# A change to a kernel

A Trainium2 kernel in raw Bass. Each change is traced through the code before it is run; then its result is given, and at the end why.

## The inputs

From the reference program:

~~~python
D_MODEL = 1024
BATCH = 1
SEQ = 256
DEPTH = 1
GRID_W = 64
CTX_LEN = 256
NH_M = 4
DQK_M = D_MODEL // 8
DV_M = D_MODEL // 4
MLSTM_CHUNK = 128
NH_D = 8
DH_D = D_MODEL // 16
Q_BLOCK = 128
ROPE_BASE = 10000.0
N_EXPERTS = 32
TOP_K = 4
D_FF = D_MODEL
SWIGLU_LIMIT = 7.0
SWIGLU_ALPHA = 1.702
EXPERT_BLOCK = 128
NORM_EPS = 1e-6
SPLIT_SIZES = (NH_M * DQK_M, NH_M * DQK_M, NH_M * DV_M, 4 * NH_M, NH_M * DV_M,
               NH_D * 2 * DH_D, NH_D * 2 * DH_D, NH_D * 2 * DH_D, D_MODEL, D_MODEL)
IN_COLS = sum(SPLIT_SIZES)
DEPTH_2 = 2
N_META = 16
BLOCK = 128
PAD = BLOCK - N_META
D_RNN = D_MODEL
LRU_BLOCKS = 8
LRU_BS = D_RNN // LRU_BLOCKS
LRU_C = 8.0
CONV_A = 4
N_Q_HEADS = 16
N_KV_HEADS = 2
HEAD_DIM = 64
Q_PER_KV = N_Q_HEADS // N_KV_HEADS
WINDOW = 128
Q_DIM = N_Q_HEADS * HEAD_DIM
KV_DIM = N_KV_HEADS * HEAD_DIM
EVEN_IN = 2 * D_RNN + Q_DIM + 2 * KV_DIM
EVEN_MIX = D_RNN + Q_DIM
D_SSM = 2 * D_MODEL
SSD_HEADDIM = 64
SSD_HEADS = D_SSM // SSD_HEADDIM
def setup_inputs(seed=0):
    out = dict(first_inputs(seed))
    for name, value in second_inputs(seed + 1).items():
        if name != "x":
            out[name + "_2"] = value
    return out
def setup_inputs(seed=0):
    import zlib
    import numpy as np
    out = dict(_drawn_inputs(seed))
    spreads = {}
    factors = {'mlstm_norm_g': 15.088,
     'diff_norm_g': 9.536,
     'router_b': 3.156,
     'exp_b1': 8.0,
     'exp_b2': 37.553,
     'l0_lru_b_a_2': 40.372,
     'l0_lru_b_x_2': 8.0,
     'l0_ffn_conv_b_2': 5.439,
     'l1_ssm_conv_b_2': 7.747,
     'l1_ffn_conv_b_2': 8.0,
     'norm2_g': 2.673}
    for name, (base, spread) in spreads.items():
        noise = np.random.default_rng([zlib.crc32(name.encode()), seed]).standard_normal(out[name].shape)
        drawn = base * np.exp(spread * noise) if base else spread * noise
        out[name] = jnp.asarray(drawn.astype(out[name].dtype))
    for name, factor in factors.items():
        out[name] = (out[name] * factor).astype(out[name].dtype)
    return out
~~~

## The kernel

This version passes the check below. Parts that the changes do not touch are left out, as marked.

~~~python
import math
from contextlib import ExitStack
import concourse.bass as bass
from concourse import mybir
import numpy as np
F32 = mybir.dt.float32
I32 = mybir.dt.int32
U32 = mybir.dt.uint32
ALU = mybir.AluOpType
ACT = mybir.ActivationFunctionType
AX_X = mybir.AxisListType.X
P = 128
D = 1024
KT = D // P
T = 256
TT = T // P
EPS = 1e-6
NH_M, DV_M = 4, 256
NH_D, DH_D = 8, 64
LAM_INIT = 0.8 - 0.6 * math.exp(-0.3 * 0)
GRID_W, ROPE_BASE = 64, 10000.0
NE, TOPK, FF = 32, 4, 1024
# ... lines 23 to 33 left out
ITEMS, STARTS = [], []
# ... lines 35 to 55 left out
ROW_BANKS = (2, 3, 6)
META = 16
L = META + T
HEADS2, HD = 16, 64
# ... lines 60 to 62 left out
DS = 2 * D
ST = DS // P
SH, SG = 32, 8
# ... lines 66 to 72 stand in the diff
NL = 2
def layout(items):
    at, out = 0, {}
# ... lines 76 to 79 left out
PARAM, NPARAM = layout([
# ... lines 81 to 83 left out
    ("lru_lam", 8), ("sinks", HEADS2), ("f0_pre", 8), ("f0_post", 8), ("f0_cw", 3 * 44), ("f0_cb", 44),
    ("l1_pre", 8), ("l1_post", 8), ("ssm_cw", 4 * CT), ("ssm_cb", CT), ("dt_bias", 1), ("a_log", 1),
    ("d_skip", ST), ("gnorm", ST), ("f1_pre", 8), ("f1_post", 8), ("f1_cw", 3 * 44), ("f1_cb", 44)])
# ... lines 87 to 93 stand in the diff
    def put(name, value):
        at, n = CONST[name]
        out[:, at:at + n] = np.asarray(value, np.float32).reshape(-1, n)
# ... lines 97 to 128 left out
    pen = np.full((P, 3, L), PEN_OFF)
    for i, (t0, n) in enumerate(TOK):
# ... lines 131 to 135 left out
        pen[:n, i] = np.where(band, -dist, np.where(meta, -np.minimum(dist, P), PEN_OFF))
    put("pen", np.concatenate([pen[:, i, :t0 + n] for i, (t0, n) in enumerate(TOK)], axis=1))
    strip = np.zeros((P, STRIP))
# ... lines 139 to 144 stand in the diff
    a = np.asarray(a, np.float32).reshape(-1, P)
# ... lines 146 to 148 left out
    def put(name, value):
        at, n = PARAM[name]
        out[:, at:at + n] = np.asarray(value).reshape(-1, n)
# ... lines 152 to 191 left out
    kt = k // P // parts
# ... lines 193 to 198 left out
def lay_out(i):
# ... lines 200 to 227 left out
    for n in (0, 1):
        out[f"w_up{n}"] = units(interleave(i[f"l{n}_ffn_w_up_2"]))
# ... lines 230 to 236 stand in the diff
        self.eng, self.sem, self.n = eng, sem, 0
# ... lines 238 to 243 left out
        self.eng, self.sem, self.i, self.per, self.n = eng, sem, i, per, 0
# ... lines 245 to 253 left out
def program(nc, dram, out):
    with ExitStack() as ctx:
        def sb(name, shape, dt=F32):
            return ctx.enter_context(nc.sbuf_tensor(name, shape, dt))
        sems = {}
        def sem(name):
            if name not in sems:
                sems[name] = ctx.enter_context(nc.semaphore(name))
            return sems[name]
# ... lines 263 to 268 left out
        small = sb("small", [P, 512])
        bank = ctx.enter_context(nc.psum_tensor("bank", [P, 8, 512], F32))
# ... lines 271 to 273 left out
        def take(*shape, at=None):
            n = int(np.prod(shape))
            a = Place.at if at is None else at
            if at is None:
                Place.at += n
            Place.top = max(Place.top, a + n)
            assert a + n <= ARENA, (a + n, ARENA)
            v = arena[:, a:a + n]
            if len(shape) == 2:
                v = v.rearrange("p (a b) -> p a b", a=shape[0])
            if len(shape) == 3:
                v = v.rearrange("p (a b c) -> p a b c", a=shape[0], b=shape[1])
            return v
        def prm(name, a=0, n=1):
            at = PARAM[name][0] + a
            return par[:, at:at + n]
        def cst(name, a=0, n=None):
            at, size = CONST[name]
            return con[:, at + a:at + a + (size if n is None else n)]
        ident, ones = cst("ident"), cst("ones")
        stream = []
        for name, first, last in (("w_ada", 0, KT), ("w_proj", 0, 24), ("w_ada", KT, 3 * KT), ("w_merge", 0, 16),
                                  ("w_out", 0, 4)):
# ... lines 297 to 344 left out
        def tile_out(eng, at, last_in_unit):
            if last_in_unit:
                at.unit += 1
                eng.wait_ge(sem("unit_used"), at.unit)
            else:
                at.tile += 1
                eng.wait_ge(sem("tile_done"), at.tile)
            b = at.out % NL
            at.out += 1
            return bank[:, 6 + b, :], sem(f"bank_read{b}")
        def tile_skip(at, last_in_unit):
            if last_in_unit:
                at.unit += 1
            else:
                at.tile += 1
            at.out += 1
        def project(pe, at, n_units, rhs, n):
            for _ in range(n_units):
                s = slot_filled(pe, at)
                for c in range(2):
                    o = out_bank(pe, at)
                    for k in range(KT):
                        mm = pe.matmul(o[:, 0:n], ring[:, s, k * 256 + c * P:k * 256 + (c + 1) * P], rhs(k),
                                       start=(k == 0), stop=(k == KT - 1))
                    mm.then_inc(sem("tile_done") if c == 0 else sem("unit_used"), 1)
                at.unit += 1
        def project_tokens(pe, at, n_units, lhs, tiles):
            for _ in range(n_units):
                s = slot_filled(pe, at)
                for t in range(tiles):
                    o = out_bank(pe, at)
                    for k in range(KT):
                        mm = pe.matmul(o[:, 0:256], lhs(k, t), ring[:, s, k * 256:(k + 1) * 256],
# ... lines 378 to 393 stand in the diff
                act.activation(dst(k), src(k), ACT.Square).then_inc(sem("squares"), 1)
        def norm_sums(pe, at, sq, n, tiles=KT):
            for k in range(tiles):
                pe.wait_ge(sem("squares"), at.norm + k + 1)
# ... lines 398 to 400 left out
        def norm_root(act, at, dst, n, width):
            at.norm += 1
            act.wait_ge(sem("norm_sum"), at.norm)
            act.activation(dst, bank[:, NB_NORM, 0:n], ACT.Sqrt, bias=cst("eps"), scale=1.0 / width)\
               .then_inc(sem("norm_root"), 1)
        def norm_inverse(dve, at, chain, rs):
            at.norm += 1
            dve.wait_ge(sem("norm_root"), at.norm)
            chain(dve.reciprocal(rs, rs))
        def phase(eng, n):
            eng.drain().then_inc(sem("phase"), 1)
            eng.wait_ge(sem("phase"), 4 * n)
# ... lines 413 to 435 left out
        mrow = take(2, 2 * T)
# ... lines 437 to 446 left out
        gt1 = sb("gt1", [P, 4, 16])
# ... lines 448 to 479 left out
        Place.at = 30720
# ... lines 481 to 504 left out
        Place.at = 0
# ... lines 506 to 509 left out
        second = Place.at
# ... lines 511 to 524 left out
        Place.at = second
# ... lines 526 to 529 left out
        Place.at = second
        zs = take(ST, L)
        xb = take(CT, L)
        xt = take(3, DS)
        dtr = take(L)
        csr = take(L)
        dt1 = take(L)
# ... lines 537 to 549 stand in the diff
        ssk = sb("ssk", [P, 2, 3])
        lru1 = sb("lru1", [P, KT])
        lru2 = sb("lru2", [P, KT])
        lru3 = sb("lru3", [P, KT])
# ... lines 554 to 559 stand in the diff
        wdt = sb("wdt", [P, KT, SH])
        block = ctx.enter_context(nc.Block())
        @block.sync
        def _(sp):
# ... lines 564 to 579 left out
                    sp.wait_ge(sem("phase"), 4 * 4)
# ... lines 581 to 608 left out
            sp.wait_ge(sem("phase"), 4 * LAST_PHASE)
# ... lines 610 to 612 left out
        def _(act):
# ... lines 614 to 626 left out
            for k in range(KT):
                act.activation(sq.rearrange("p a (b c) -> p (a b) c", c=512)[:, k, 0:T], xT[:, k, :], ACT.Square)
                act.activation(sq.rearrange("p a (b c) -> p (a b) c", c=512)[:, k, T:2 * T], ctxT[:, k, :],
                               ACT.Square).then_inc(sem("squares"), 1)
# ... lines 631 to 633 left out
            act.activation(ada[:, 0, :], bank[:, 6, :], ACT.Copy).then_inc(sem("ada_copied"), 1)
# ... lines 635 to 640 left out
            def copy_tiles(n_units, dst, width, func=ACT.Copy):
                for n in range(2 * n_units):
                    o, free = tile_out(act, at, n % 2 == 1)
                    act.activation(dst(n), o[:, 0:width], func).then_inc(free, 1)
            def copy_tokens(n_units, dst):
                for n in range(n_units):
                    for t in range(4):
                        o, free = tile_out(act, at, t == 3)
# ... lines 649 to 668 stand in the diff
                act.wait_ge(sem("arg_ready"), i + 1)
# ... lines 670 to 672 left out
                act.activation(emt[:, i % 2, :], bank[:, 2 + i % 2, T:2 * T], ACT.Exp).then_inc(sem("decay_ready"), 1)
            decay(0)
            for i in range(8):
# ... lines 676 to 678 left out
                act.activation(dabs, bank[:, 5, 0:T], ACT.Abs).then_inc(sem("dabs_ready"), 1)
            at.unit += 2 * KT
            phase(act, 1)
            act.activation(ada[:, :, :], bank[:, 6:8, :], ACT.Copy).then_inc(sem("ada_copied"), 1)
            norm_squares(act, lambda k: aout[:, k, :], lambda k: sq8[:, k, :])
            act.wait_ge(sem("head_sums"), 1)
            act.activation(rs8[:, 0:4, :], bank[:, 0:2, :].rearrange("p a (b c) -> p (a b) c", c=T), ACT.Sqrt,
                           bias=cst("eps"), scale=1.0 / DV_M).then_inc(sem("head_root"), 1)
            phase(act, 2)
            act.wait_ge(sem("lambda_step"), 2)
            act.activation(lamc[:, 2:4], bank[:, 4, 0:2], ACT.Exp).then_inc(sem("lambda_step"), 1)
# ... lines 690 to 712 left out
                           bias=cst("eps"), scale=1.0 / (2 * DH_D)).then_inc(sem("head_root"), 1)
# ... lines 714 to 832 left out
            def result_tiles(parts):
                for k in range(KT):
                    for _ in range(parts - 1):
                        at.unit += 1
                    o, free = tile_out(act, at, True)
                    act.activation(sqb[:, k, :], o[:, 0:L], ACT.Square).then_inc(sem("squares"), 1)
                    act.activation(ym[:, k, :], o[:, 0:L], ACT.Copy).then_inc(free, 1)
                norm_root(act, at, rsb, L, D)
            def ffn():
                pre_norm()
                for j in range(FT):
                    if j >= 2:
                        act.wait_ge(sem("ffn_conv"), at.ffn + j - 1)
                    for c in range(2):
                        o, free = tile_out(act, at, c == 1)
                        act.activation(up[:, j % 2, c, 2:], o[:, 0:L], ACT.Copy).then_inc(free, 1)
                    if j >= 1:
                        ffn_gelu(j - 1)
                ffn_gelu(FT - 1)
                at.ffn += FT
# ... lines 853 to 888 left out
            def swa_out(i):
# ... lines 890 to 895 left out
                if i % 2 == 1:
                    act.wait_ge(sem("swa_pv"), i + 1)
                    act.activation(mix[:, 8 + i // 2, :], bank[:, 7, 0:L], ACT.Copy).then_inc(sem("swa_result"), 1)
            for i in range(HEADS2):
                if i == 8:
                    act.wait_ge(sem("lru_ratio"), 8)
                    act.activation(th[:, :, :], th[:, :, :], ACT.Sqrt, scale=2.0).then_inc(sem("lru_root"), 1)
                act.wait_ge(sem("swa_negmax"), i + 1)
                b = i % 2
                for t, (t0, n) in enumerate(TOK):
                    s = sc[0:n, i % 3, SC[t]:SC[t] + t0 + n]
                    act.activation(s, s, ACT.Exp, bias=snm[0:n, b, t:t + 1],
                                   scale=HD ** -0.5, accum_out=sden[0:n, b, t:t + 1])
                act.activation(ssk[:, b, :], snm[:, b, :], ACT.Exp, bias=prm("sinks", i)).then_inc(sem("swa_exp"), 1)
# ... lines 910 to 915 left out
            ffn()
            result_tiles(2)
# ... lines 918 to 926 stand in the diff
            for n in range(CT):
                o, free = tile_out(act, at, n % 2 == 1)
                if n >= 4:
                    act.wait_ge(sem("ssm_conv"), n - 3)
                act.activation(xp[:, n % 4, 3:], o[:, 0:L], ACT.Copy).then_inc(free, 1)
                if n >= 2:
# ... lines 933 to 974 stand in the diff
            chain = Chain(dve, sem("dve_chain"))
# ... lines 976 to 978 left out
            def modulation(g, b):
# ... lines 980 to 982 left out
                bias = prm("ada_b", 16 * g, 16).rearrange("p (q c) -> p q c", q=4)
# ... lines 984 to 991 left out
            for k in range(KT):
                dve.scalar_tensor_tensor(out=u[:, k, lat], in0=xT[:, k, :], scalar=A1[:, 0, k:k + 1],
# ... lines 994 to 1011 stand in the diff
                    seg = slice(a0, a0 + T) if d == 0 else slice(a0 + T - 1, a0 - 1 if a0 else None, -1)
# ... lines 1013 to 1018 left out
            for d in range(2):
                for part in (1, 0):
                    a0 = part * T
                    seg = slice(a0, a0 + T) if d == 0 else slice(a0 + T - 1, a0 - 1 if a0 else None, -1)
                    prev = (2 * T - 1) if d == 0 else T
                    chain(dve.tensor_tensor_scan(out=mrow[0:4, d, seg], data0=arow[0:4, d, seg],
                                                 data1=arow[0:4, d, seg],
                                                 initial=0.0 if part else mrow[0:4, d, prev:prev + 1],
# ... lines 1027 to 1033 stand in the diff
                for c in range(4):
# ... lines 1035 to 1048 left out
            def divide(i):
# ... lines 1050 to 1056 left out
                ins.then_inc(sem("m_fin"), 1)
# ... lines 1058 to 1064 stand in the diff
                    decay_args(i + 1)
# ... lines 1066 to 1165 left out
            dve.tensor_scalar(perm[0:2 * NE, :], cst("ranks")[0:2 * NE, :], rank[0:2 * NE, :], None, ALU.is_equal)\
# ... lines 1167 to 1173 left out
            chain(dve.tensor_tensor(over[0:1, :], bank[0:1, 7, 2 * NE:3 * NE], cst("caps")[0:1, :], ALU.subtract))
# ... lines 1175 to 1251 left out
                dve.tensor_scalar(over[:, :], cst("caps"), -2.0 * GROUP, None, ALU.add).then_inc(sem("more_start"), 1)
# ... lines 1253 to 1304 left out
            def post_norm(g):
                norm_inverse(dve, at, chain, rsb)
                for k in range(KT):
                    ins = dve.scalar_tensor_tensor(out=ym[:, k, :], in0=ym[:, k, :], scalar=prm(g, k), in1=rsb,
                                                   op0=ALU.mult, op1=ALU.mult)
                chain(ins)
                chain(dve.tensor_tensor(hT[:, :, :], hT[:, :, :], ym[:, :, :], ALU.add))
            def conv(dst, src, w, b, taps, last):
                chain(dve.tensor_scalar(dst, src[:, 0:L], w(0), b, ALU.mult, ALU.add))
                for k in range(1, taps):
                    ins = dve.scalar_tensor_tensor(out=dst, in0=src[:, k:k + L], scalar=w(k), in1=dst,
                                                   op0=ALU.mult, op1=ALU.add)
                    if k < taps - 1 or last is None:
                        chain(ins)
                    else:
                        ins.then_inc(last, 1)
# ... lines 1321 to 1365 left out
                    ins = dve.scalar_tensor_tensor(out=sc[0:n, i % 3, a:a + w], in0=cst("pen", a, w)[0:n, :],
                                                   scalar=cst("slope", i, 1)[0:n, :],
                                                   in1=bank[0:n, 2 * (i % 3) + part, 0:w], op0=ALU.mult, op1=ALU.add)
# ... lines 1369 to 1413 left out
            post_norm("f0_post")
            phase(dve, 13)
# ... lines 1416 to 1430 stand in the diff
            dve.wait_ge(sem("dt_step"), 3)
            log1p(dve, chain, dt1[0:SH, :], dt2[0:SH, :], dt3[0:SH, :])
            chain(dve.scalar_tensor_tensor(out=dtr[0:SH, :], in0=dtr[0:SH, :], scalar=0.0, in1=dt1[0:SH, :],
                                           op0=ALU.max, op1=ALU.add))
            chain(dve.tensor_scalar(dt1[0:SH, :], dtr[0:SH, :], acl[0:SH, 0:1], -1.0, ALU.mult, ALU.mult))
# ... lines 1436 to 1502 stand in the diff
                phase(pool, n)
            pool.dma_start(b1r[0:NE, :], dram["b1rows"]).then_inc(sem("b1_loaded"), 16)
# ... lines 1505 to 1511 stand in the diff
            at = Count()
# ... lines 1513 to 1540 left out
            for t in range(4):
# ... lines 1542 to 1566 stand in the diff
            pe.wait_ge(sem("bank_read1"), at.out // 2)
# ... lines 1568 to 1605 left out
                pe.wait_ge(sem("squares"), at.norm + k + 1)
# ... lines 1607 to 1645 left out
                pe.wait_ge(sem("squares"), at.norm + k + 1)
# ... lines 1647 to 1866 left out
            def post_norm():
                norm_sums(pe, at, lambda k: sqb[:, k, :], L)
            def ffn():
                pre_norm()
                project(pe, at, FT, ub_k, L)
                at.ffn += FT
                pe.wait_ge(sem("ffn_act"), at.ffn)
                project_deep(pe, at, 2, FT // 2, lambda k: actF[:, k, :], L)
                post_norm()
# ... lines 1876 to 1920 left out
            for i in range(HEADS2):
# ... lines 1922 to 1926 left out
                for c, (s0, m) in enumerate(TOK):
                    for t in range(c, 3):
                        t0, n = TOK[t]
# ... lines 1930 to 1939 left out
            ffn()
# ... lines 1941 to 2006 stand in the diff
    chain(dve.tensor_tensor(s, s, e, ALU.mult))
# ... lines 2008 to 2010 left out
        chain(dve.scalar_tensor_tensor(out=q, in0=q, scalar=1.0 / n, in1=e, op0=ALU.add, op1=ALU.mult))
    chain(dve.scalar_tensor_tensor(out=q, in0=q, scalar=1.0, in1=s, op0=ALU.add, op1=ALU.mult))
# ... lines 2013 to 2025 left out
~~~

## The check

Each version is built for the chip and then run in the instruction-level simulator with its race detector on. The run must end, and the outputs must be finite and agree with the reference within bounds. A version can fail by a data race, a semaphore race, a deadlock, NaN or inf, wrong values, a read of memory that it has not written, or a refusal by the build. The simulator fills memory that was never written with NaN and refuses most reads of bytes that still belong to an earlier tile.

## Change 1, to the kernel above

~~~diff
--- before.py
+++ after.py
@@ -66,7 +66,7 @@
 CT = 32
 LRU_C = 8.0
 TOK = [(0, 128), (128, 128), (256, 16)]
-SEG = [0, 272, 416]
+SEG = [144, 0, 416]
 STRIP = 432
 R = 6
 UW = 2048
@@ -87,7 +87,7 @@
 CONST, NCONST = layout([
     ("ident", P), ("ones", P), ("before", P), ("perm", P), ("mask", 2 * 512), ("cos", T), ("sin", T),
     ("slot", GROUP * max(CAPACITY)), ("iota", 2 * NE), ("tie", NE), ("tie_col", 1), ("half", 1), ("expert", 1),
-    ("ranks", 2 * NE), ("caps", NE), ("slope", HEADS2), ("pen", 3 * P + L), ("causal", STRIP), ("eps", 1)])
+    ("ranks", 2 * NE), ("caps", NE), ("slope", HEADS2), ("pen", 3 * P + L), ("causal", STRIP), ("gsel", 2 * SG - 1), ("eps", 1)])
 PEN_OFF = -1.0e30
 def constants():
     out = np.zeros((P, NCONST), np.float32)
@@ -139,6 +139,7 @@
     for i, (t0, n) in enumerate(TOK):
         strip[:, SEG[i]:SEG[i] + L - t0] = (p + t0) <= np.arange(t0, L)[None, :]
     put("causal", strip)
+    put("gsel", np.arange(2 * SG - 1)[None, :] == SG - 1)
     put("eps", np.full((P, 1), EPS))
     return out
 def columns(a):
@@ -230,7 +231,8 @@
         out[f"w_down{n}"] = deep_units(i[f"l{n}_ffn_w_down_2"], 2)
     return {name: np.ascontiguousarray(a) for name, a in out.items()}
 ARENA = 31744
-LAST_PHASE = 20
+LAST_PHASE = 17
+DECAYS = 6
 MERGE0 = (48, 40, 64)
 class Chain:
     def __init__(self, eng, sem):
@@ -378,16 +380,20 @@
                                        start=(k == 0), stop=(k == KT - 1))
                     mm.then_inc(sem("tile_done") if t < tiles - 1 else sem("unit_used"), 1)
                 at.unit += 1
-        def project_deep(pe, at, parts, kt, rhs, n, outs=KT):
-            for _ in range(outs):
+        def project_deep(pe, at, parts, kt, rhs, n, outs=KT, first=None):
+            for out in range(outs):
                 o = out_bank(pe, at)
                 for part in range(parts):
                     s = slot_filled(pe, at)
                     for k in range(kt):
+                        if out == 0 and first is not None:
+                            first(part * kt + k)
                         mm = pe.matmul(o[:, 0:n], ring[:, s, k * P:(k + 1) * P], rhs(part * kt + k),
                                        start=(part == 0 and k == 0), stop=(part == parts - 1 and k == kt - 1))
                     mm.then_inc(sem("unit_used"), 1)
                     at.unit += 1
+        def x_turns(u):
+            return (2 * u - 2, 2 * u - 1) if 1 <= u <= 6 else ()
         NB_NORM = 5
         def norm_squares(act, src, dst, tiles=KT):
             for k in range(tiles):
@@ -537,13 +543,15 @@
         dt2 = take(L)
         dt3 = take(L)
         strips = Place.at
-        cbm = take(2, STRIP)
-        dec = take(2, STRIP)
-        wts = take(2, STRIP)
+        cbm = take(2, SEG[2])
+        dec = take(DECAYS, SEG[2])
+        dec3 = take(SH, META)
+        cbm3 = take(SG, META)
         xp = take(4, L + 3, at=strips)
         xv = take(4, L, at=strips + 4 * (L + 3))
-        sq16 = take(ST, L, at=second + ST * L)
-        rs16 = take(SG, L, at=second + 2 * ST * L)
+        assert strips + 4 * (2 * L + 3) <= strips + (2 + DECAYS) * SEG[2]
+        diag = small[:, :].rearrange("p (h t) -> p h t", h=SH)
+        rs8g = dt1
         smx = sb("smx", [P, 2, 3])
         snm = sb("snm", [P, 2, 3])
         sden = sb("sden", [P, 2, 3])
@@ -554,6 +562,7 @@
         nlru = sb("nlru", [P, KT])
         dtc = sb("dtc", [P, 3, SH])
         csc = sb("csc", [P, 3, SH])
+        csp = sb("csp", [P, 2, SH])
         acl = sb("acl", [P, 2])
         wg = sb("wg", [P, KT, 16])
         wr = sb("wr", [P, KT, NE])
@@ -649,20 +658,20 @@
                         act.activation(dst[:, t, n * 256:(n + 1) * 256], o[:, 0:256], ACT.Copy).then_inc(free, 1)
             copy_tiles(2, lambda n: qm[:, n, :], T)
             copy_tiles(2, lambda n: km[:, n, :], 2 * T)
-            act.wait_ge(sem("gates_biased"), 1)
+            act.wait_ge(sem("gate_step"), 2)
             chain(act.activation(gt1[:, :, :], gtok[:, :, :], ACT.Abs))
-            act.activation(gt1[:, :, :], gt1[:, :, :], ACT.Exp, scale=-1.0).then_inc(sem("gate_exp"), 1)
+            act.activation(gt1[:, :, :], gt1[:, :, :], ACT.Exp, scale=-1.0).then_inc(sem("gate_step"), 1)
             copy_tokens(4, vm)
-            act.wait_ge(sem("gates_turned"), 1)
+            act.wait_ge(sem("gate_step"), 5)
             for d in range(2):
                 for kind in range(2):
                     ins = act.activation(grow[0:4, d, kind, :], bank[0:4, 2 * d + kind, :], ACT.Copy)
-            ins.then_inc(sem("grow_ready"), 1)
+            ins.then_inc(sem("gate_step"), 1)
             copy_tiles(4, lambda n: og[:, n, :], T, ACT.Sigmoid)
             copy_tiles(4, lambda n: qd[:, n, :], T)
-            act.wait_ge(sem("acol_turned"), 1)
+            act.wait_ge(sem("gate_step"), 8)
             act.activation(acol[:, :, :, :], bank[:, 4, 0:32].rearrange("p (a b c) -> p a b c", a=2, b=4),
-                           ACT.Copy).then_inc(sem("acol_ready"), 1)
+                           ACT.Copy).then_inc(sem("gate_step"), 1)
             copy_tiles(4, lambda n: kd[:, n, :], 2 * T)
             copy_tokens(4, vd)
             def decay(i):
@@ -918,9 +927,22 @@
             phase(act, 13)
             phase(act, 14)
             pre_norm()
+            act.wait_ge(sem("dt_step"), 2)
+            act.activation(acl[0:SH, 0:1], prm("a_log")[0:SH, :], ACT.Exp)
+            chain(act.activation(dt1[0:SH, :], dtr[0:SH, :], ACT.Abs))
+            act.activation(dt1[0:SH, :], dt1[0:SH, :], ACT.Exp, scale=-1.0).then_inc(sem("dt_step"), 1)
             for n in range(ST):
                 o, free = tile_out(act, at, n % 2 == 1)
                 act.activation(zs[:, n, :], o[:, 0:L], ACT.Silu).then_inc(free, 1)
+            act.wait_ge(sem("dt_step"), 6)
+            for c, (t0, n) in enumerate(TOK):
+                act.activation(csc[0:n, c, :], bank[0:n, 2, c * 64:c * 64 + SH], ACT.Copy, scale=-1.0)
+                if c < 2:
+                    act.activation(csp[:, 1 - c, :], bank[:, 2, c * 64:c * 64 + SH], ACT.Copy)
+                ins = act.activation(dtc[0:n, c, :], bank[0:n, 2, c * 64 + SH:c * 64 + 2 * SH], ACT.Copy)
+            ins.then_inc(sem("dt_step"), 1)
+            act.wait_ge(sem("dt_step"), 8)
+            act.activation(dec3[0:META, :, :], dec3[0:META, :, :], ACT.Exp).then_inc(sem("dt_step"), 1)
             def conv_silu(n):
                 act.wait_ge(sem("ssm_conv"), n + 1)
                 act.activation(xb[:, n, :], xv[:, n % 4, :], ACT.Silu).then_inc(sem("ssm_silu"), 1)
@@ -933,42 +955,31 @@
                     conv_silu(n - 2)
             conv_silu(CT - 2)
             conv_silu(CT - 1)
-            act.wait_ge(sem("dt_step"), 2)
-            act.activation(acl[0:SH, 0:1], prm("a_log")[0:SH, :], ACT.Exp)
-            chain(act.activation(dt1[0:SH, :], dtr[0:SH, :], ACT.Abs))
-            act.activation(dt1[0:SH, :], dt1[0:SH, :], ACT.Exp, scale=-1.0).then_inc(sem("dt_step"), 1)
             phase(act, 15)
-            for b in range(8):
-                t = b // 4
-                act.wait_ge(sem("x_turned"), b + 1)
-                act.activation(xt[:, t, (b % 4) * 512:(b % 4 + 1) * 512], bank[:, b % 2, :], ACT.Copy)\
-                   .then_inc(sem("x_turn_read"), 1)
-            for b in range(8, 12):
-                act.wait_ge(sem("x_turned"), b + 1)
-                act.activation(xt[0:META, 2, (b % 4) * 512:(b % 4 + 1) * 512], bank[0:META, b % 2, :], ACT.Copy)\
-                   .then_inc(sem("x_turn_read"), 1)
-            act.wait_ge(sem("dt_turned"), 1)
-            for c, (t0, n) in enumerate(TOK):
-                act.activation(csc[0:n, c, :], bank[0:n, 2, c * 64:c * 64 + SH], ACT.Copy, scale=-1.0)
-                act.activation(dtc[0:n, c, :], bank[0:n, 2, c * 64 + SH:c * 64 + 2 * SH], ACT.Copy)
+            def ssm_square(n):
+                act.wait_ge(sem("ssm_gated"), n + 1)
+                act.activation(xb[:, n, :], zs[:, n, :], ACT.Square).then_inc(sem("squares"), 1)
+            for h in range(SH):
+                if h >= DECAYS:
+                    act.wait_ge(sem("ssm_y"), (h - DECAYS) // 2 + 1)
+                act.wait_ge(sem("ssm_clamped"), h + 1)
+                d = dec[:, h % DECAYS, :]
+                act.activation(d[:, 0:144], d[:, 0:144], ACT.Exp, bias=csc[:, 1, h:h + 1])
+                act.activation(d[:, 144:288], d[:, 144:288], ACT.Exp, bias=csc[:, 0, h:h + 1])
+                act.activation(d[:, 288:416], bank[:, ROW_BANKS[h % 3], 288:416], ACT.Exp, bias=csc[:, 0, h:h + 1])\
+                   .then_inc(sem("ssm_decay"), 1)
+                if h % 2 == 1 and h >= 7:
+                    ssm_square((h - 7) // 2)
+            for n in range(ST - 3, ST):
+                ssm_square(n)
+            act.wait_ge(sem("group_step"), 1)
+            act.activation(rs8g[0:SG, :], bank[0:SG, 1, 0:L], ACT.Sqrt, bias=cst("eps")[0:SG, :], scale=1.0 / (DS // SG))\
+               .then_inc(sem("group_step"), 1)
+            result_tiles(1)
             phase(act, 16)
-            for h in range(SH):
-                act.wait_ge(sem("ssm_args"), h + 1)
-                act.activation(dec[:, h % 2, 0:SEG[2]], dec[:, h % 2, 0:SEG[2]], ACT.Exp)
-                act.activation(dec[0:META, h % 2, SEG[2]:], dec[0:META, h % 2, SEG[2]:], ACT.Exp)\
-                   .then_inc(sem("ssm_decay"), 1)
-            phase(act, 17)
-            norm_squares(act, lambda k: zs[:, k, :], lambda k: sq16[:, k, :], ST)
-            for g in range(SG):
-                act.wait_ge(sem("group_sums"), g + 1)
-                act.activation(rs16[:, g, :], bank[:, g, 0:L], ACT.Sqrt, bias=cst("eps"), scale=1.0 / (DS // SG))\
-                   .then_inc(sem("group_root"), 1)
-            phase(act, 18)
-            result_tiles(1)
-            phase(act, 19)
             ffn()
             result_tiles(2)
-            phase(act, 20)
+            phase(act, 17)
         @block.vector
         def _(dve):
             at = Count()
@@ -994,18 +1005,18 @@
                                          in1=rs[:, lat], op0=ALU.mult, op1=ALU.mult)
                 dve.scalar_tensor_tensor(out=u[:, k, T:2 * T], in0=ctxT[:, k, :], scalar=A1[:, 1, k:k + 1],
                                          in1=rs[:, T:2 * T], op0=ALU.mult, op1=ALU.mult).then_inc(sem("u_scaled"), 1)
-            dve.wait_ge(sem("gates_done"), 1)
+            dve.wait_ge(sem("gate_step"), 1)
             for t in range(4):
                 ins = dve.tensor_tensor(gtok[:, t, :], bank[:, 4, t * 16:(t + 1) * 16], prm("gate_b", 0, 16), ALU.add)
-            ins.then_inc(sem("gates_biased"), 1)
-            dve.wait_ge(sem("gate_exp"), 1)
+            ins.then_inc(sem("gate_step"), 1)
+            dve.wait_ge(sem("gate_step"), 3)
             log1p(dve, chain, gt1[:, :, :], gt2[:, :, :], gt3[:, :, :])
             for d in range(2):
                 chain(dve.scalar_tensor_tensor(out=gtok[:, :, 8 * d + 4:8 * d + 8], in0=gtok[:, :, 8 * d + 4:8 * d + 8],
                                                scalar=0.0, in1=gt1[:, :, 8 * d + 4:8 * d + 8],
                                                op0=ALU.min, op1=ALU.subtract))
-            dve.memset(mrow[0:4, :, :], 0.0).then_inc(sem("logf_ready"), 1)
-            dve.wait_ge(sem("grow_ready"), 1)
+            dve.memset(mrow[0:4, :, :], 0.0).then_inc(sem("gate_step"), 1)
+            dve.wait_ge(sem("gate_step"), 6)
             for d in range(2):
                 for part, init in ((1, None), (0, T)):
                     a0 = part * T
@@ -1027,7 +1038,7 @@
                                                  op0=ALU.max, op1=ALU.max))
             chain(dve.tensor_scalar(crow[0:4, :, 0, :], mrow[0:4, :, 0:T], -1.0, None, ALU.mult))
             dve.tensor_tensor(crow[0:4, :, 1, :], crow[0:4, :, 0, :], brow[0:4, :, 0:T], ALU.subtract)\
-               .then_inc(sem("rows_ready"), 1)
+               .then_inc(sem("gate_step"), 1)
             def decay_args(i):
                 h, d = i // 2, i % 2
                 dve.wait_ge(sem("m_rows"), i + 1)
@@ -1058,7 +1069,7 @@
                 dve.wait_ge(sem("m_fin"), i + 1)
                 if d == 1:
                     chain(dve.tensor_tensor(aout[:, 2 * h:2 * h + 2, :], aout[:, 2 * h:2 * h + 2, :], tmp, ALU.add))
-            dve.wait_ge(sem("acol_ready"), 1)
+            dve.wait_ge(sem("gate_step"), 9)
             decay_args(0)
             for i in range(8):
                 if i < 7:
@@ -1416,15 +1427,6 @@
             chain(dve.memset(xp[:, :, 0:3], 0.0))
             phase(dve, 14)
             pre_norm("l1_pre")
-            for n in range(ST):
-                tile_skip(at, n % 2 == 1)
-            for n in range(CT):
-                o, free = tile_out(dve, at, n % 2 == 1)
-                dve.wait_ge(free, (at.out + 1) // NL)
-                if n >= 4:
-                    dve.wait_ge(sem("ssm_silu"), n - 3)
-                conv(xv[:, n % 4, :], xp[:, n % 4, :], lambda k: prm("ssm_cw", k * CT + n), prm("ssm_cb", n), 4,
-                     sem("ssm_conv"))
             dve.wait_ge(sem("dt_step"), 1)
             dve.tensor_scalar(dtr[0:SH, :], bank[0:SH, 4, 0:L], prm("dt_bias")[0:SH, :], None, ALU.add)\
                .then_inc(sem("dt_step"), 1)
@@ -1436,67 +1438,89 @@
             chain(dve.memset(dt2[0:SH, :], 0.0))
             chain(dve.tensor_tensor_scan(out=csr[0:SH, :], data0=dt1[0:SH, :], data1=dt2[0:SH, :], initial=0.0,
                                          op0=ALU.add, op1=ALU.add))
+            dve.tensor_tensor(diag[0:SH, :, :], csr[0:SH, T:L].unsqueeze(1).to_broadcast([SH, SH, META]),
+                              ident[0:SH, 0:SH].unsqueeze(2).to_broadcast([SH, SH, META]), ALU.mult)\
+               .then_inc(sem("dt_step"), 1)
+            dve.wait_ge(sem("dt_step"), 7)
+            chain(dve.tensor_tensor(dec3[0:META, :, :], bank[0:META, 3, :].rearrange("p (h t) -> p h t", h=SH),
+                                    csc[0:META, 2, :].unsqueeze(2).to_broadcast([META, SH, META]), ALU.add))
+            dve.tensor_scalar(dec3[0:META, :, :], dec3[0:META, :, :], 0.0, None, ALU.min).then_inc(sem("dt_step"), 1)
+            def read_x(i):
+                cb, c = i // 3, i % 3
+                n = TOK[c][1]
+                dve.wait_ge(sem("x_turned"), i + 1)
+                dve.tensor_tensor(xt[0:n, c, cb * 512:(cb + 1) * 512].rearrange("p (h d) -> p h d", d=HD),
+                                  bank[0:n, i % 2, :].rearrange("p (h d) -> p h d", d=HD),
+                                  dtc[0:n, c, 8 * cb:8 * cb + 8].unsqueeze(2).to_broadcast([n, 8, HD]), ALU.mult)\
+                   .then_inc(sem("x_turn_read"), 1)
+            for n in range(ST):
+                tile_skip(at, n % 2 == 1)
+            for n in range(CT):
+                o, free = tile_out(dve, at, n % 2 == 1)
+                dve.wait_ge(free, (at.out + 1) // NL)
+                if n >= 4:
+                    dve.wait_ge(sem("ssm_silu"), n - 3)
+                conv(xv[:, n % 4, :], xp[:, n % 4, :], lambda k: prm("ssm_cw", k * CT + n), prm("ssm_cb", n), 4,
+                     sem("ssm_conv"))
+                if n >= ST and n % 2 == 1:
+                    for i in x_turns((n - ST) // 2):
+                        read_x(i)
             phase(dve, 15)
-            phase(dve, 16)
-            def ssm_args(h):
+            dve.wait_ge(sem("ssm_cb"), 1)
+            chain(dve.tensor_tensor(cbm3[0:META, :, :], bank[0:META, 6, 0:SG * META].rearrange("p (g t) -> p g t", g=SG),
+                                    cst("causal", SEG[2], META)[0:META, :].unsqueeze(1).to_broadcast([META, SG, META]), ALU.mult))
+            dve.wait_ge(sem("dt_step"), 9)
+            dve.tensor_tensor(dec3[0:META, :, :].rearrange("p (g j) t -> p g j t", g=SG),
+                              dec3[0:META, :, :].rearrange("p (g j) t -> p g j t", g=SG),
+                              cbm3[0:META, :, :].unsqueeze(2).to_broadcast([META, SG, SH // SG, META]), ALU.mult)\
+               .then_inc(sem("cb_read"), 1)
+            def ssm_clamp(h):
+                dve.wait_ge(sem("ssm_rows"), h + 1)
+                if h >= DECAYS:
+                    dve.wait_ge(sem("ssm_y"), (h - DECAYS) // 2 + 1)
+                dve.tensor_tensor(dec[:, h % DECAYS, 0:288].rearrange("p (a b) -> p a b", a=2),
+                                  bank[:, ROW_BANKS[h % 3], 0:288].rearrange("p (a b) -> p a b", a=2),
+                                  csp[:, :, h:h + 1].to_broadcast([P, 2, 144]), ALU.min).then_inc(sem("ssm_clamped"), 1)
+            def ssm_weights(h):
+                g = h // 4
                 if h % 4 == 0:
-                    g = h // 4
-                    dve.wait_ge(sem("ssm_cb"), g + 1)
-                    m = cst("causal")
-                    dve.tensor_tensor(cbm[:, g % 2, 0:SEG[2]], bank[:, g % 2, 0:SEG[2]], m[:, 0:SEG[2]], ALU.mult)
-                    dve.tensor_tensor(cbm[0:META, g % 2, SEG[2]:], bank[0:META, g % 2, SEG[2]:STRIP],
-                                      m[0:META, SEG[2]:STRIP], ALU.mult).then_inc(sem("cb_read"), 1)
-                dve.wait_ge(sem("ssm_rows"), h + 1)
-                if h >= 2:
-                    dve.wait_ge(sem("ssm_weights"), h - 1)
-                for c, (t0, n) in enumerate(TOK):
-                    ins = dve.tensor_scalar(dec[0:n, h % 2, SEG[c]:SEG[c] + L - t0],
-                                            bank[0:n, ROW_BANKS[h % 3], SEG[c]:SEG[c] + L - t0],
-                                            csc[0:n, c, h:h + 1], 0.0, ALU.add, ALU.min)
-                ins.then_inc(sem("ssm_args"), 1)
-            def ssm_weights(h):
+                    dve.wait_ge(sem("ssm_cb"), g + 2)
+                    dve.tensor_tensor(cbm[:, g % 2, :], bank[:, 0, 0:SEG[2]], cst("causal", 0, SEG[2]), ALU.mult)\
+                       .then_inc(sem("cb_read"), 1)
                 dve.wait_ge(sem("ssm_decay"), h + 1)
-                dve.wait_ge(sem("cb_read"), h // 4 + 1)
-                if h >= 2:
-                    dve.wait_ge(sem("ssm_y"), h - 1)
-                for c, (t0, n) in enumerate(TOK):
-                    seg = slice(SEG[c], SEG[c] + L - t0)
-                    ins = dve.scalar_tensor_tensor(out=wts[0:n, h % 2, seg], in0=dec[0:n, h % 2, seg],
-                                                   scalar=dtc[0:n, c, h:h + 1], in1=cbm[0:n, (h // 4) % 2, seg],
-                                                   op0=ALU.mult, op1=ALU.mult)
-                ins.then_inc(sem("ssm_weights"), 1)
+                dve.wait_ge(sem("cb_read"), g + 2)
+                dve.tensor_tensor(dec[:, h % DECAYS, :], dec[:, h % DECAYS, :], cbm[:, g % 2, :], ALU.mult)\
+                   .then_inc(sem("ssm_weights"), 1)
             def ssm_result(n):
-                dve.wait_ge(sem("ssm_y"), 2 * n + 2)
+                dve.wait_ge(sem("ssm_y"), n + 1)
                 dve.scalar_tensor_tensor(out=xb[:, n, :], in0=xb[:, n, :], scalar=prm("d_skip", n),
                                          in1=bank[:, 4 + n % 2, 0:L], op0=ALU.mult, op1=ALU.add)\
                    .then_inc(sem("ssm_y_read"), 1)
-                dve.wait_ge(sem("ssm_y_read"), n + 1)
-                chain(dve.tensor_tensor(zs[:, n, :], zs[:, n, :], xb[:, n, :], ALU.mult))
-            ssm_args(0)
+            ssm_clamp(0)
+            ssm_clamp(1)
             for h in range(SH):
-                if h < SH - 1:
-                    ssm_args(h + 1)
+                if h + 2 < SH:
+                    ssm_clamp(h + 2)
                 ssm_weights(h)
-                if h % 2 == 0 and h >= 2:
-                    ssm_result(h // 2 - 1)
-            ssm_result(SH // 2 - 1)
-            phase(dve, 17)
-            for g in range(SG):
-                dve.wait_ge(sem("group_root"), g + 1)
-                chain(dve.reciprocal(rs16[:, g, :], rs16[:, g, :]))
-                for n in (2 * g, 2 * g + 1):
-                    chain(dve.scalar_tensor_tensor(out=zs[:, n, :], in0=zs[:, n, :], scalar=prm("gnorm", n),
-                                                   in1=rs16[:, g, :], op0=ALU.mult, op1=ALU.mult))
-            phase(dve, 18)
+                if h % 2 == 1 and h >= 3:
+                    ssm_result((h - 3) // 2)
+            ssm_result(ST - 1)
+            dve.wait_ge(sem("group_step"), 2)
+            dve.reciprocal(rs8g[0:SG, :], rs8g[0:SG, :]).then_inc(sem("group_step"), 1)
+            for n in range(ST):
+                g = n // 2
+                dve.wait_ge(sem("group_spread"), g + 1)
+                dve.scalar_tensor_tensor(out=zs[:, n, :], in0=zs[:, n, :], scalar=prm("gnorm", n),
+                                         in1=bank[:, g % 6, 0:L], op0=ALU.mult, op1=ALU.mult).then_inc(sem("zs_ready"), 1)
             for k in range(KT):
                 tile_skip(at, True)
             post_norm("l1_post")
-            phase(dve, 19)
+            phase(dve, 16)
             ffn(1)
             at.unit += 2 * KT
             at.out += KT
             post_norm("f1_post")
-            phase(dve, 20)
+            phase(dve, 17)
         @block.gpsimd
         def _(pool):
             for n in range(1, 5):
@@ -1505,7 +1529,12 @@
             pool.dma_start(b2r[0:NE, :], dram["b2rows"]).then_inc(sem("b2_loaded"), 16)
             phase(pool, 5)
             pool.memset(ys[:, :, :], 0.0).then_inc(sem("ys_cleared"), 1)
-            for n in range(6, LAST_PHASE + 1):
+            for n in range(6, 16):
+                phase(pool, n)
+            for n in range(ST):
+                pool.wait_ge(sem("ssm_y_read"), n + 1)
+                pool.tensor_tensor(zs[:, n, :], zs[:, n, :], xb[:, n, :], ALU.mult).then_inc(sem("ssm_gated"), 1)
+            for n in range(16, LAST_PHASE + 1):
                 phase(pool, n)
         @block.tensor
         def _(pe):
@@ -1542,25 +1571,25 @@
                 for k in range(KT):
                     mm = pe.matmul(bank[:, 4, t * 16:(t + 1) * 16], u_tok(k, t), wg[:, k, :],
                                    start=(k == 0), stop=(k == KT - 1))
-            mm.then_inc(sem("gates_done"), 1)
+            mm.then_inc(sem("gate_step"), 1)
             project(pe, at, 2, u_lat, T)
             project(pe, at, 2, u_all, 2 * T)
             project_tokens(pe, at, 4, u_tok, 4)
-            pe.wait_ge(sem("logf_ready"), 1)
+            pe.wait_ge(sem("gate_step"), 4)
             for d in range(2):
                 for kind in range(2):
                     for t in range(4):
                         c = 8 * d + 4 * kind
                         mm = pe.transpose(bank[0:4, 2 * d + kind, t * P:(t + 1) * P], gtok[:, t, c:c + 4], ident)
-            mm.then_inc(sem("gates_turned"), 1)
+            mm.then_inc(sem("gate_step"), 1)
             project(pe, at, 4, u_lat, T)
             project(pe, at, 4, u_lat, T)
-            pe.wait_ge(sem("rows_ready"), 1)
+            pe.wait_ge(sem("gate_step"), 7)
             for d in range(2):
                 for c in range(4):
                     mm = pe.transpose(bank[:, 4, (4 * d + c) * 4:(4 * d + c) * 4 + 4],
                                       arow[0:4, d, c * P:(c + 1) * P], cst("ident")[0:4, 0:4])
-            mm.then_inc(sem("acol_turned"), 1)
+            mm.then_inc(sem("gate_step"), 1)
             project(pe, at, 4, u_all, 2 * T)
             project_tokens(pe, at, 4, u_tok, 4)
             pe.wait_ge(sem("bank_read0"), at.out // 2)
@@ -1941,66 +1970,96 @@
             phase(pe, 13)
             phase(pe, 14)
             pre_norm()
-            project(pe, at, 24, ub_k, L)
             for k in range(KT):
                 mm = pe.matmul(bank[0:SH, 4, 0:L], wdt[:, k, :], ub[:, k, :], start=(k == 0), stop=(k == KT - 1))
             mm.then_inc(sem("dt_step"), 1)
-            phase(pe, 15)
-            for b in range(12):
-                t0, n = TOK[b // 4]
-                if b >= 2:
-                    pe.wait_ge(sem("x_turn_read"), b - 1)
-                for c in range(4):
-                    mm = pe.transpose(bank[0:n, b % 2, c * P:(c + 1) * P], xb[:, 4 * (b % 4) + c, t0:t0 + n], ident)
-                mm.then_inc(sem("x_turned"), 1)
+            project(pe, at, ST // 2, ub_k, L)
+            pe.wait_ge(sem("dt_step"), 4)
+            pe.matmul(bank[0:META, 3, :], ones[0:SH, 0:META], diag[0:SH, :, :], start=True, stop=True).then_inc(sem("dt_step"), 1)
             for c, (t0, n) in enumerate(TOK):
                 pe.transpose(bank[0:n, 2, c * 64:c * 64 + SH], csr[0:SH, t0:t0 + n], ident[0:SH, 0:SH])
                 mm = pe.transpose(bank[0:n, 2, c * 64 + SH:c * 64 + 2 * SH], dtr[0:SH, t0:t0 + n], ident[0:SH, 0:SH])
-            mm.then_inc(sem("dt_turned"), 1)
-            phase(pe, 16)
+            mm.then_inc(sem("dt_step"), 1)
+            def turn_x(i):
+                cb, (t0, n) = i // 3, TOK[i % 3]
+                if i >= 2:
+                    pe.wait_ge(sem("x_turn_read"), i - 1)
+                if i % 3 == 0:
+                    pe.wait_ge(sem("ssm_silu"), 4 * cb + 4)
+                for c in range(4):
+                    mm = pe.transpose(bank[0:n, i % 2, c * P:(c + 1) * P], xb[:, 4 * cb + c, t0:t0 + n], ident)
+                mm.then_inc(sem("x_turned"), 1)
+            project(pe, at, ST // 2, ub_k, L)
+            for step in range(SG):
+                project(pe, at, 1, ub_k, L)
+                for i in x_turns(step):
+                    turn_x(i)
+            phase(pe, 15)
+            for g in range(SG):
+                mm = pe.matmul(bank[0:META, 6, g * META:(g + 1) * META], xb[:, ST + g, T:L], xb[:, ST + SG + g, T:L],
+                               start=True, stop=True)
+            mm.then_inc(sem("ssm_cb"), 1)
             def ssm_rows(h):
                 if h % 4 == 0:
                     g = h // 4
-                    if g >= 2:
-                        pe.wait_ge(sem("cb_read"), g - 1)
-                    for c, (t0, n) in enumerate(TOK):
-                        mm = pe.matmul(bank[0:n, g % 2, SEG[c]:SEG[c] + L - t0], xb[:, ST + g, t0:t0 + n],
+                    if g >= 1:
+                        pe.wait_ge(sem("cb_read"), g + 1)
+                    for c, (t0, n) in enumerate(TOK[0:2]):
+                        mm = pe.matmul(bank[:, 0, SEG[c]:SEG[c] + L - t0], xb[:, ST + g, t0:t0 + n],
                                        xb[:, ST + SG + g, t0:L], start=True, stop=True)
                     mm.then_inc(sem("ssm_cb"), 1)
+                if h == 2:
+                    pe.wait_ge(sem("cb_read"), 1)
                 if h >= 3:
-                    pe.wait_ge(sem("ssm_args"), h - 2)
-                for c, (t0, n) in enumerate(TOK):
-                    mm = pe.matmul(bank[0:P, ROW_BANKS[h % 3], SEG[c]:SEG[c] + L - t0],
+                    pe.wait_ge(sem("ssm_decay"), h - 2)
+                for c, (t0, n) in enumerate(TOK[0:2]):
+                    mm = pe.matmul(bank[:, ROW_BANKS[h % 3], SEG[c]:SEG[c] + L - t0],
                                    cst("ident", h, 1)[0:SH, :].to_broadcast([SH, P]), csr[0:SH, t0:L],
                                    start=True, stop=True)
                 mm.then_inc(sem("ssm_rows"), 1)
-            ssm_rows(0)
-            ssm_rows(1)
-            for h in range(SH):
-                if h < SH - 2:
-                    ssm_rows(h + 2)
-                pe.wait_ge(sem("ssm_weights"), h + 1)
-                n, s = h // 2, 64 * (h % 2)
-                if n >= 2 and h % 2 == 0:
+            def group_sum(n):
+                pe.wait_ge(sem("squares"), at.norm + n + 1)
+                mm = pe.matmul(bank[0:SG, 1, 0:L], cst("gsel", SG - 1 - n // 2, SG), xb[:, n, :],
+                               start=(n == 0), stop=(n == ST - 1))
+                if n == ST - 1:
+                    mm.then_inc(sem("group_step"), 1)
+            for h in range(3):
+                ssm_rows(h)
+            for n in range(ST):
+                for h in (2 * n + 3, 2 * n + 4):
+                    if h < SH:
+                        ssm_rows(h)
+                pe.wait_ge(sem("ssm_weights"), 2 * n + 2)
+                if n >= 2:
                     pe.wait_ge(sem("ssm_y_read"), n - 1)
                 for c, (t0, m) in enumerate(TOK):
-                    mm = pe.matmul(bank[s:s + 64, 4 + n % 2, t0:L], xt[0:m, c, h * HD:(h + 1) * HD],
-                                   wts[0:m, h % 2, SEG[c]:SEG[c] + L - t0], start=(c == 0), stop=(c == 2),
-                                   skip_group_check=True)
+                    for h in (2 * n, 2 * n + 1):
+                        w = dec[:, h % DECAYS, SEG[c]:SEG[c] + L - t0] if c < 2 else dec3[0:META, h, :]
+                        s = 64 * (h % 2)
+                        mm = pe.matmul(bank[s:s + 64, 4 + n % 2, t0:L], xt[0:m, c, h * HD:(h + 1) * HD], w,
+                                       start=(c == 0), stop=(c == 2), skip_group_check=True)
                 mm.then_inc(sem("ssm_y"), 1)
+                if n >= 4:
+                    group_sum(n - 4)
+            for n in range(ST - 4, ST):
+                group_sum(n)
+            at.norm += ST
+            def spread(g):
+                pe.matmul(bank[:, g % 6, 0:L], cst("ident", g, 1)[0:SG, :].to_broadcast([SG, P]), rs8g[0:SG, :],
+                          start=True, stop=True).then_inc(sem("group_spread"), 1)
+            def first_out(k):
+                pe.wait_ge(sem("zs_ready"), k + 1)
+                if k == 4:
+                    spread(6)
+                    spread(7)
+            pe.wait_ge(sem("group_step"), 3)
+            for g in range(6):
+                spread(g)
+            project_deep(pe, at, 1, ST, lambda k: zs[:, k, :], L, first=first_out)
+            post_norm()
+            phase(pe, 16)
+            ffn()
             phase(pe, 17)
-            for g in range(SG):
-                for n in (2 * g, 2 * g + 1):
-                    pe.wait_ge(sem("squares"), at.norm + n + 1)
-                    mm = pe.matmul(bank[:, g, 0:L], ones, sq16[:, n, :], start=(n % 2 == 0), stop=(n % 2 == 1))
-                mm.then_inc(sem("group_sums"), 1)
-            at.norm += ST
-            phase(pe, 18)
-            project_deep(pe, at, 1, ST, lambda k: zs[:, k, :], L)
-            post_norm()
-            phase(pe, 19)
-            ffn()
-            phase(pe, 20)
 def log1p(dve, chain, e, s, q):
     chain(dve.tensor_scalar(s, e, 2.0, None, ALU.add))
     chain(dve.reciprocal(s, s))
~~~

### Trace

1. The hunks in order.
 - `SEG` becomes `[144, 0, 416]`, and a `gsel` constant of 15 columns is added.
 - `LAST_PHASE` goes from 20 to 17, and `DECAYS = 6` is new.
 - `project_deep` gains `first`, and `x_turns` is new.
 - In the arena, `cbm` and `dec` narrow to 416 columns. `dec3` and `cbm3` are added. `wts`, `sq16` and `rs16` go. `diag` views `small` and `rs8g` is `dt1`. `csp` is a new tensor.
 - The gate semaphores merge into `gate_step`.
 - On ACT, the dt work moves ahead of the z tiles, and the decay loop, squares and group root share phase 16.
 - On DVE, the dt work moves ahead of conv. `read_x`, `ssm_clamp`, `ssm_weights`, `ssm_result` and the group scaling are rewritten.
 - Pool multiplies `zs` by `xb`.
 - On PE, `turn_x`, CB, rows, y, `group_sum` and `spread` are rewritten over banks 0 to 6.

2. Can two `gate_step` increments meet one wait? The sequence is PE 1; DVE waits 1, makes 2; ACT waits 2, makes 3; DVE waits 3, makes 4; PE waits 4, makes 5; ACT waits 5, makes 6; DVE waits 6, makes 7; PE waits 7, makes 8; ACT waits 8, makes 9; DVE waits 9. Each increment follows a wait for its predecessor, so the merged counter is strictly serial.

3. `dt_step` runs PE 1, DVE 2, ACT 3, DVE 4 (`diag`), PE 5 and 6, ACT 7, DVE 8, ACT 9. PE's two increments are on the `diag` matmul and on the last transpose after it, which complete in program order, and ACT waits for 6. DVE waits for 7 before it reads bank 3, so the `diag` matmul is covered too. ACT makes 3 before its z copies, so PE's `wait_ge(sem("dt_step"), 4)` after 8 z units has no cycle.

4. The dt matmul now precedes the projection and reads `ub[:, k, :]` directly. Is `ub` ready? PE's `pre_norm` and `ub_k` are left out, as are the users of `small`. No printed line shows a missing order here, so both stay residual risk.

5. Shapes of the third tile. `ones[0:SH, 0:META]` against `diag` `[32, 32*16]` gives 16 x 512 in bank 3, exactly one bank, holding csr[h, 256+t]. Adding `csc[0:16, 2, h]` gives cs_t - cs_s, clamped at 0 and then exponentiated. `cbm3` takes bank 6 columns 0:128 with causal columns 416:432. Its broadcast over j needs three free dims (g, j, t), which matches a three-pattern 3-D tensor_tensor. Each of these DVE operations has at most one PSUM tensor input.

6. Segments 0 and 1. Causal puts tile 1 in columns 0:144 and tile 0 in 144:416. The clamp is `min(row, csp[:, a, h])`, where a=0 is tile 1 through `csp[:, 1 - c, :]`. The Exp biases are `csc` 1 for 0:144 and `csc` 0 for 144:288 and 288:416. Is the unclamped part safe? Column 288 is t=144, beyond every s <= 127, and cs falls with t, so the exponent is at most 0. All 416 columns are written before the weights multiply.

7. Space. `dec` plus `cbm` is 8*416 = 3328 floats, against 4*547 = 2188 for `xp` and `xv`, so `dec3` lies beyond both. That matters because `dec3` is live during conv. The strips grow from 2592 to 3968 floats. `second` is left out, so the arena total cannot be formed. `take` asserts it.

8. x turns. `x_turns` gives i=0,1 at u=1 up to i=10,11 at u=6, twelve in all. PE turns i=0 after unit u=1, with silu >= 4. i=9 is at u=5 with silu >= 16. `turn_x(2)` needs `x_turn_read` 1, made by DVE after conv 19. Could conv and turns block each other? Unit u's second tile needs ACT's copy of tile 16+2u-1. ACT's preceding iteration needed conv 16+2u-4, which DVE runs after the reads of u-3, and those turns are already issued. No cycle forms. `dtc` is ready at step 7, before the reads, and the x scaling replaces the dt factor once.

9. CB and rows. `ssm_cb` is 1 for tile 3 and g+2 for a group. `cb_read` is 1, then g+2. PE for g=1 waits `cb_read` 2, made in `ssm_weights(0)`. Rows h=2 write bank 6 after `cb_read` 1. Rows h=3 reuse bank 2 after `ssm_decay` 1. ACT reads 288:416 only after `ssm_clamped` h+1, so DVE and ACT never read that bank together, which the Trainium skill's PSUM page would count as a collision. Clearing only the clamp's read would not have sufficed, but decay comes last and covers both.

10. `dec` slots. Clamp 6 reuses slot 0 after `ssm_y` 1, the pair 0,1. Clamp 31 waits (25)//2+1 = 13, pair 12 holding h=25. ACT has the same wait for its 288:416 write.
 - Deadlock trial at DVE h=4: clamp 6 needs rows 6, issued by PE in n=1 after n=0, which needs weights 2. That is met.
 - Middle, h=15: clamp 17 needs rows 17 in PE n=7. PE n=6 needed weights 14, `ssm_y_read` 5 and square 2. Square 2 follows ACT decay 11 and result 2, all earlier.
 - Last, n=15: weights 32, `ssm_y_read` 14. Result 13 is made at h=29. Closed.

11. Squares. ACT writes `xb[:, n, :]` after `ssm_gated` n+1, which Pool makes after reading it. The last loop square is (31-7)//2 = 12, then 13 to 15. B and C sit in slots 16 to 31, untouched. Pool touches SBUF only. `zs` is scaled by DVE after `group_step` 2, behind all squares. PE's count takes `at.norm += ST`, matching 16 increments.

12. Group sum. The slice at 7-g of `gsel` puts its one at column g. Bank 1 holds a single open group through the loop. Does another start hit it? CB uses bank 0, rows 2, 3 and 6, y 4 and 5. Since `start=True` clears one bank over the written quadrants, the sum survives.

13. Spread. Banks 0 to 5 are written after `group_step` 3. Bank 1 was read by ACT before step 2. Row banks were drained by ACT earlier, and y banks by DVE's results before step 3. `spread(6)` and `spread(7)` overwrite banks 0 and 1 at k=4 after `zs_ready` 5, when n=0 to 3 have been read. DVE needs group 6 only at n=12, so that wait is reachable. `post_norm` reuses bank 5 only after all 16 `zs_ready`.

14. y matmuls interleave partitions 0:64 and 64:128 of one bank. Those are different quadrants, so neither start clears the other, and each c=0 matmul covers all 272 columns.

15. Phases. Every engine reaches 15, 16, 17; Pool runs 6..15, its work, then 16..17, and SP waits 68. With phases 17 and 18 gone, ACT's first `sqb`/`ym` write needs tile 0 of the output, which needs `zs_ready` 16, hence every `xb`, `dec` and `rs8g` use is behind it. Intermediate SP waits are partly left out.

16. No fault follows from the printed lines. The riskiest new access is the overwrite of banks 0 and 1 by the late spreads, closed by `pe.wait_ge(sem("zs_ready"), k + 1)` at k=4. Next is ACT's read beside the clamp, closed by `ssm_clamped`. The remaining doubt is the unseen `ub` wait, `small` and the arena total. The forecast is a pass.

Verdict before the run: it passes the check (chance of passing: 80 in 100).

### Result

The version passed the check. It also gave the right result on a Trainium2 chip.

## Why change 1 passed

A near version produced NaN or inf:

~~~text
NonfiniteError: dt.float32@bank_set+3344:[[4096, 128], [1, 144]]_acted has 57 nonfinite elements, 0.30924479166666663%
~~~

From that version to this one:

~~~diff
--- before.py
+++ after.py
@@ -67,5 +67,5 @@
 LRU_C = 8.0
 TOK = [(0, 128), (128, 128), (256, 16)]
-SEG = [0, 272, 416]
+SEG = [144, 0, 416]
 STRIP = 432
 R = 6
@@ -563,4 +563,5 @@
         dtc = sb("dtc", [P, 3, SH])
         csc = sb("csc", [P, 3, SH])
+        csp = sb("csp", [P, 2, SH])
         acl = sb("acl", [P, 2])
         wg = sb("wg", [P, KT, 16])
@@ -937,4 +938,6 @@
             for c, (t0, n) in enumerate(TOK):
                 act.activation(csc[0:n, c, :], bank[0:n, 2, c * 64:c * 64 + SH], ACT.Copy, scale=-1.0)
+                if c < 2:
+                    act.activation(csp[:, 1 - c, :], bank[:, 2, c * 64:c * 64 + SH], ACT.Copy)
                 ins = act.activation(dtc[0:n, c, :], bank[0:n, 2, c * 64 + SH:c * 64 + 2 * SH], ACT.Copy)
             ins.then_inc(sem("dt_step"), 1)
@@ -958,12 +961,12 @@
                 act.activation(xb[:, n, :], zs[:, n, :], ACT.Square).then_inc(sem("squares"), 1)
             for h in range(SH):
-                act.wait_ge(sem("ssm_rows"), h + 1)
                 if h >= DECAYS:
                     act.wait_ge(sem("ssm_y"), (h - DECAYS) // 2 + 1)
-                for c, (t0, n) in enumerate(TOK[0:2]):
-                    seg = slice(SEG[c], SEG[c] + L - t0)
-                    ins = act.activation(dec[:, h % DECAYS, seg], bank[:, ROW_BANKS[h % 3], seg], ACT.Exp,
-                                         bias=csc[:, c, h:h + 1])
-                ins.then_inc(sem("ssm_decay"), 1)
+                act.wait_ge(sem("ssm_clamped"), h + 1)
+                d = dec[:, h % DECAYS, :]
+                act.activation(d[:, 0:144], d[:, 0:144], ACT.Exp, bias=csc[:, 1, h:h + 1])
+                act.activation(d[:, 144:288], d[:, 144:288], ACT.Exp, bias=csc[:, 0, h:h + 1])
+                act.activation(d[:, 288:416], bank[:, ROW_BANKS[h % 3], 288:416], ACT.Exp, bias=csc[:, 0, h:h + 1])\
+                   .then_inc(sem("ssm_decay"), 1)
                 if h % 2 == 1 and h >= 7:
                     ssm_square((h - 7) // 2)
@@ -1472,4 +1475,11 @@
                               cbm3[0:META, :, :].unsqueeze(2).to_broadcast([META, SG, SH // SG, META]), ALU.mult)\
                .then_inc(sem("cb_read"), 1)
+            def ssm_clamp(h):
+                dve.wait_ge(sem("ssm_rows"), h + 1)
+                if h >= DECAYS:
+                    dve.wait_ge(sem("ssm_y"), (h - DECAYS) // 2 + 1)
+                dve.tensor_tensor(dec[:, h % DECAYS, 0:288].rearrange("p (a b) -> p a b", a=2),
+                                  bank[:, ROW_BANKS[h % 3], 0:288].rearrange("p (a b) -> p a b", a=2),
+                                  csp[:, :, h:h + 1].to_broadcast([P, 2, 144]), ALU.min).then_inc(sem("ssm_clamped"), 1)
             def ssm_weights(h):
                 g = h // 4
@@ -1480,6 +1490,6 @@
                 dve.wait_ge(sem("ssm_decay"), h + 1)
                 dve.wait_ge(sem("cb_read"), g + 2)
-                dve.scalar_tensor_tensor(out=dec[:, h % DECAYS, :], in0=dec[:, h % DECAYS, :], scalar=1.0,
-                                         in1=cbm[:, g % 2, :], op0=ALU.min, op1=ALU.mult).then_inc(sem("ssm_weights"), 1)
+                dve.tensor_tensor(dec[:, h % DECAYS, :], dec[:, h % DECAYS, :], cbm[:, g % 2, :], ALU.mult)\
+                   .then_inc(sem("ssm_weights"), 1)
             def ssm_result(n):
                 dve.wait_ge(sem("ssm_y"), n + 1)
@@ -1487,5 +1497,9 @@
                                          in1=bank[:, 4 + n % 2, 0:L], op0=ALU.mult, op1=ALU.add)\
                    .then_inc(sem("ssm_y_read"), 1)
+            ssm_clamp(0)
+            ssm_clamp(1)
             for h in range(SH):
+                if h + 2 < SH:
+                    ssm_clamp(h + 2)
                 ssm_weights(h)
                 if h % 2 == 1 and h >= 3:
~~~

The easiest place to break is the decay factor. Columns 0:288 include pairs with t before s. There the running sum is larger at t than at s, so the row plus the `csc` bias is positive and can overflow `ACT.Exp`. `ssm_clamp` takes `ALU.min` of the row and `csp` first, which holds the exponent at or below 0. The unclamped columns 288:416 are tile 0 with t from 144, while s is at most 127, so the exponent cannot be positive. `SEG = [144, 0, 416]` puts the columns needing the clamp side by side.

The near version exponentiated the raw row and applied `ALU.min` with 1.0 in `ssm_weights`, after the overflow. Its message fits: offset 3344 is 6*512 + 272, that is bank 6, where the old `SEG` put tile 1, 144 columns wide. 57 of 128*144 = 18432 elements is 0.309 percent. Which head it was is not printed; `h % 3 == 2` gives bank 6.

The deciding rule comes from the message: an activation result must be finite, even if a later minimum and mask would discard it. The near version on a chip: not run.

The trace in hindsight. The forecast was right. Step 6 decided it: the clamp bounds columns 0:288, and for the rest "column 288 is t=144, beyond every s <= 127". Steps 9 and 10 close what the clamp adds, the shared row bank and the reuse of `dec` slots. Step 16 ranks the late spreads as riskiest, while the near run shows that the exponent was the place that had broken; step 6 had closed it. Steps 4, 7 and 15 left doubts on unprinted lines: the `ub` wait, the users of `small`, the arena total and the intermediate SP waits. The passing build and run, and the right result on the chip, show no fault from any of them, without printing the protecting lines.

To carry over. When a causal decay is exponentiated before its mask, check that every column's exponent is bounded before the Exp; a minimum after it does not stop this simulator from refusing the inf. For columns left unclamped, recount the token ranges that make the exponent nonpositive.
